# Intra-chunk decay of the SSD scan: negated cumulative sum, with subtraction and exponential fused on the scalar engine

A Trainium2 kernel in Tile, reviewed for correctness before it was run.

## The reference

~~~python
import math
import jax, jax.numpy as jnp
from jax import lax
import numpy as np
D_MODEL = 1024
BATCH = 1
SEQ = 1024
DEPTH = 1
CHUNK = 64
N_MIXERS = 2
N_SSM_LAYERS = (DEPTH + N_MIXERS - 1) // N_MIXERS
N_ATTN_LAYERS = DEPTH // N_MIXERS
SSM_EXPAND = 2
SSM_D_INNER = SSM_EXPAND * D_MODEL
SSM_HEAD_DIM = 64
SSM_HEADS = SSM_D_INNER // SSM_HEAD_DIM
SSM_GROUPS = 8
SSM_HPG = SSM_HEADS // SSM_GROUPS
SSM_STATE = 128
SSM_CONV = 4
SSM_CONV_DIM = SSM_D_INNER + 2 * SSM_GROUPS * SSM_STATE
SSM_IN_DIM = SSM_D_INNER + SSM_CONV_DIM + SSM_HEADS
DIFF_HEAD_DIM = 64
DIFF_HEADS = D_MODEL // (2 * DIFF_HEAD_DIM)
DIFF_V_DIM = 2 * DIFF_HEAD_DIM
Q_BLOCK = 128
FF_DIM = 4 * D_MODEL
DEEPNORM_ALPHA = (2 * DEPTH) ** 0.25
DEEPNORM_BETA = (8 * DEPTH) ** -0.25
EPS = 1e-5
kernel_name = "hybrid_ssd_diffattn_deepnorm_adaln"
def layer_norm(x, g, b):
    xf = x.astype(jnp.float32)
    mu = jnp.mean(xf, axis=-1, keepdims=True)
    xc = xf - mu
    var = jnp.mean(xc * xc, axis=-1, keepdims=True)
    y = xc * lax.rsqrt(var + EPS) * g.astype(jnp.float32) + b.astype(jnp.float32)
    return y.astype(x.dtype)
def causal_depthwise_conv(x, w, b):
    k = w[:, None, :].astype(x.dtype)
    y = lax.conv_general_dilated(x, k, window_strides=(1,), padding=[(SSM_CONV - 1, 0)],
                                 dimension_numbers=("NWC", "WIO", "NWC"),
                                 feature_group_count=x.shape[-1])
    return y + b
def ssd_scan(xdt, a, bm, cm):
    bsz, s = xdt.shape[:2]
    nc = s // CHUNK
    X = xdt.reshape(bsz, nc, CHUNK, SSM_GROUPS, SSM_HPG, SSM_HEAD_DIM)
    A = a.reshape(bsz, nc, CHUNK, SSM_GROUPS, SSM_HPG)
    Bc = bm.reshape(bsz, nc, CHUNK, SSM_GROUPS, SSM_STATE)
    Cc = cm.reshape(bsz, nc, CHUNK, SSM_GROUPS, SSM_STATE)
    A_cs = jnp.cumsum(A, axis=2)
    causal = jnp.tril(jnp.ones((CHUNK, CHUNK), dtype=bool))[:, :, None, None]
    seg = A_cs[:, :, :, None] - A_cs[:, :, None, :]
    decay = jnp.exp(jnp.where(causal, seg, -jnp.inf))
    cb = jnp.einsum('bclgn,bcsgn->bclsg', Cc, Bc)
    y_diag = jnp.einsum('bclsgr,bcsgrp->bclgrp', cb[..., None] * decay, X)
    decay_states = jnp.exp(A_cs[:, :, -1:] - A_cs)
    states = jnp.einsum('bclgn,bclgrp->bcgrpn', Bc, X * decay_states[..., None])
    chunk_decay = jnp.exp(A_cs[:, :, -1])
    def step(h, inp):
        s_c, d_c = inp
        return d_c[..., None, None] * h + s_c, h
    h0 = jnp.zeros_like(states[:, 0])
    _, prev = lax.scan(step, h0, (jnp.moveaxis(states, 1, 0), jnp.moveaxis(chunk_decay, 1, 0)))
    prev = jnp.moveaxis(prev, 0, 1)
    y_off = jnp.einsum('bclgn,bcgrpn->bclgrp', Cc, prev) * jnp.exp(A_cs)[..., None]
    return (y_diag + y_off).reshape(bsz, s, SSM_GROUPS, SSM_HPG, SSM_HEAD_DIM)
def gated_rmsnorm(y, z, w):
    bsz, s, _ = y.shape
    g = (y.astype(jnp.float32) * jax.nn.silu(z.astype(jnp.float32)))
    g = g.reshape(bsz, s, SSM_GROUPS, SSM_D_INNER // SSM_GROUPS)
    g = g * lax.rsqrt(jnp.mean(g * g, axis=-1, keepdims=True) + EPS)
    return (g.reshape(bsz, s, SSM_D_INNER) * w.astype(jnp.float32)).astype(z.dtype)
def ssd_mixer(u, w_in, conv_w, conv_b, dt_bias, a_log, d_skip, norm_w, w_out):
    bsz, s, _ = u.shape
    zxbcdt = u @ w_in
    z = zxbcdt[..., :SSM_D_INNER]
    xbc = zxbcdt[..., SSM_D_INNER:SSM_D_INNER + SSM_CONV_DIM]
    dt = zxbcdt[..., SSM_D_INNER + SSM_CONV_DIM:]
    xbc = jax.nn.silu(causal_depthwise_conv(xbc, conv_w, conv_b))
    xs = xbc[..., :SSM_D_INNER].reshape(bsz, s, SSM_GROUPS, SSM_HPG, SSM_HEAD_DIM)
    bm = xbc[..., SSM_D_INNER:SSM_D_INNER + SSM_GROUPS * SSM_STATE].reshape(bsz, s, SSM_GROUPS, SSM_STATE)
    cm = xbc[..., SSM_D_INNER + SSM_GROUPS * SSM_STATE:].reshape(bsz, s, SSM_GROUPS, SSM_STATE)
    dt = jax.nn.softplus(dt.astype(jnp.float32) + dt_bias.astype(jnp.float32))
    dt = dt.reshape(bsz, s, SSM_GROUPS, SSM_HPG)
    a = -jnp.exp(a_log.astype(jnp.float32)).reshape(SSM_GROUPS, SSM_HPG)
    y = ssd_scan(xs * dt[..., None], dt * a, bm, cm)
    y = y + d_skip.reshape(SSM_GROUPS, SSM_HPG)[:, :, None] * xs
    y = gated_rmsnorm(y.reshape(bsz, s, SSM_D_INNER).astype(u.dtype), z, norm_w)
    return y @ w_out
def diff_attention(u, w_qkv, lq1, lk1, lq2, lk2, subln_w, w_out, lambda_init):
    bsz, s, _ = u.shape
    qkv = u @ w_qkv
    q = qkv[..., :D_MODEL].reshape(bsz, s, DIFF_HEADS, 2, DIFF_HEAD_DIM).transpose(0, 2, 3, 1, 4)
    k = qkv[..., D_MODEL:2 * D_MODEL].reshape(bsz, s, DIFF_HEADS, 2, DIFF_HEAD_DIM).transpose(0, 2, 3, 1, 4)
    v = qkv[..., 2 * D_MODEL:].reshape(bsz, s, DIFF_HEADS, DIFF_V_DIM).transpose(0, 2, 1, 3)
    lam = (jnp.exp(jnp.sum(lq1.astype(jnp.float32) * lk1.astype(jnp.float32)))
           - jnp.exp(jnp.sum(lq2.astype(jnp.float32) * lk2.astype(jnp.float32))) + lambda_init)
    scale = DIFF_HEAD_DIM ** -0.5
    nq = s // Q_BLOCK
    qb = q.reshape(bsz, DIFF_HEADS, 2, nq, Q_BLOCK, DIFF_HEAD_DIM).transpose(3, 0, 1, 2, 4, 5)
    key_chunk = jnp.arange(s) // CHUNK
    def block(args):
        q_blk, idx = args
        sc = jnp.einsum('bhiqd,bhikd->bhiqk', q_blk, k).astype(jnp.float32) * scale
        q_chunk = (idx * Q_BLOCK + jnp.arange(Q_BLOCK)) // CHUNK
        mask = key_chunk[None, :] <= q_chunk[:, None]
        p = jax.nn.softmax(jnp.where(mask, sc, -jnp.inf), axis=-1)
        attn = p[:, :, 0] - lam * p[:, :, 1]
        return jnp.einsum('bhqk,bhkv->bhqv', attn.astype(v.dtype), v)
    o = lax.map(block, (qb, jnp.arange(nq)))
    o = o.transpose(1, 2, 0, 3, 4).reshape(bsz, DIFF_HEADS, s, DIFF_V_DIM).astype(jnp.float32)
    o = o * lax.rsqrt(jnp.mean(o * o, axis=-1, keepdims=True) + EPS)
    o = o * subln_w.astype(jnp.float32) * (1.0 - lambda_init)
    o = o.transpose(0, 2, 1, 3).reshape(bsz, s, DIFF_HEADS * DIFF_V_DIM).astype(u.dtype)
    return o @ w_out
def sq_relu_mlp(u, w1, w2):
    h = jax.nn.relu(u @ w1)
    return (h * h) @ w2
def setup_inputs(seed: int = 0) -> dict:
    key = jax.random.key(seed)
    ks = jax.random.split(key, 32)
    f32 = jnp.float32
    def nrm(k, shape, s):
        return s * jax.random.normal(k, shape, f32)
    NS, NA = N_SSM_LAYERS, N_ATTN_LAYERS
    dt0 = jnp.exp(jax.random.uniform(ks[14], (NS, SSM_HEADS), f32, math.log(1e-3), math.log(1e-1)))
    dt_bias = dt0 + jnp.log(-jnp.expm1(-dt0))
    return {
        "x": nrm(ks[0], (BATCH, SEQ, D_MODEL), 1.0),
        "c": nrm(ks[1], (BATCH, D_MODEL), 1.0),
        "ada_w": nrm(ks[2], (DEPTH, D_MODEL, 6 * D_MODEL), 0.5 * D_MODEL ** -0.5),
        "ada_b": nrm(ks[3], (DEPTH, 6 * D_MODEL), 0.02),
        "ln1_g": 1.0 + nrm(ks[4], (DEPTH, D_MODEL), 0.02),
        "ln1_b": nrm(ks[5], (DEPTH, D_MODEL), 0.02),
        "ln2_g": 1.0 + nrm(ks[6], (DEPTH, D_MODEL), 0.02),
        "ln2_b": nrm(ks[7], (DEPTH, D_MODEL), 0.02),
        "mlp_w1": nrm(ks[8], (DEPTH, D_MODEL, FF_DIM), D_MODEL ** -0.5),
        "mlp_w2": nrm(ks[9], (DEPTH, FF_DIM, D_MODEL), DEEPNORM_BETA * FF_DIM ** -0.5),
        "ssm_w_in": nrm(ks[10], (NS, D_MODEL, SSM_IN_DIM), D_MODEL ** -0.5),
        "ssm_conv_w": nrm(ks[11], (NS, SSM_CONV, SSM_CONV_DIM), SSM_CONV ** -0.5),
        "ssm_conv_b": nrm(ks[12], (NS, SSM_CONV_DIM), 0.02),
        "ssm_dt_bias": dt_bias,
        "ssm_a_log": jnp.log(jax.random.uniform(ks[15], (NS, SSM_HEADS), f32, 1.0, 16.0)),
        "ssm_d": 1.0 + nrm(ks[16], (NS, SSM_HEADS), 0.02),
        "ssm_norm_w": 1.0 + nrm(ks[17], (NS, SSM_D_INNER), 0.02),
        "ssm_w_out": nrm(ks[18], (NS, SSM_D_INNER, D_MODEL), DEEPNORM_BETA * SSM_D_INNER ** -0.5),
        "attn_w_qkv": nrm(ks[19], (NA, D_MODEL, 3 * D_MODEL), D_MODEL ** -0.5),
        "attn_lq1": nrm(ks[20], (NA, DIFF_HEAD_DIM), 0.1),
        "attn_lk1": nrm(ks[21], (NA, DIFF_HEAD_DIM), 0.1),
        "attn_lq2": nrm(ks[22], (NA, DIFF_HEAD_DIM), 0.1),
        "attn_lk2": nrm(ks[23], (NA, DIFF_HEAD_DIM), 0.1),
        "attn_subln_w": 1.0 + nrm(ks[24], (NA, DIFF_V_DIM), 0.02),
        "attn_w_out": nrm(ks[25], (NA, D_MODEL, D_MODEL), DEEPNORM_BETA * D_MODEL ** -0.5),
    }
def reference(x, c, ada_w, ada_b, ln1_g, ln1_b, ln2_g, ln2_b, mlp_w1, mlp_w2,
              ssm_w_in, ssm_conv_w, ssm_conv_b, ssm_dt_bias, ssm_a_log, ssm_d,
              ssm_norm_w, ssm_w_out, attn_w_qkv, attn_lq1, attn_lk1, attn_lq2,
              attn_lk2, attn_subln_w, attn_w_out):
    cond = jax.nn.silu(c)
    for i in range(DEPTH):
        mods = (cond @ ada_w[i] + ada_b[i])[:, None, :]
        sh1, sc1, g1, sh2, sc2, g2 = jnp.split(mods, 6, axis=-1)
        h = x * (1 + sc1) + sh1
        j = i // N_MIXERS
        if i % N_MIXERS == 0:
            y = ssd_mixer(h, ssm_w_in[j], ssm_conv_w[j], ssm_conv_b[j], ssm_dt_bias[j],
                          ssm_a_log[j], ssm_d[j], ssm_norm_w[j], ssm_w_out[j])
        else:
            lambda_init = 0.8 - 0.6 * math.exp(-0.3 * i)
            y = diff_attention(h, attn_w_qkv[j], attn_lq1[j], attn_lk1[j], attn_lq2[j],
                               attn_lk2[j], attn_subln_w[j], attn_w_out[j], lambda_init)
        x = layer_norm(DEEPNORM_ALPHA * x + g1 * y, ln1_g[i], ln1_b[i])
        h = x * (1 + sc2) + sh2
        x = layer_norm(DEEPNORM_ALPHA * x + g2 * sq_relu_mlp(h, mlp_w1[i], mlp_w2[i]), ln2_g[i], ln2_b[i])
    return x
_first_inputs = setup_inputs
def setup_inputs(seed=0):
    import zlib
    import numpy as np
    out = dict(_first_inputs(seed))
    spreads = {}
    factors = {'ada_b': 2.981,
     'ln1_g': 7.842,
     'ln1_b': 7.336,
     'ln2_g': 7.484,
     'ln2_b': 7.851,
     'ssm_conv_b': 8.0,
     'ssm_d': 33.29,
     'ssm_norm_w': 27.517}
    for name, (base, spread) in spreads.items():
        noise = np.random.default_rng([zlib.crc32(name.encode()), seed]).standard_normal(out[name].shape)
        drawn = base * np.exp(spread * noise) if base else spread * noise
        out[name] = __import__('jax').numpy.asarray(drawn.astype(out[name].dtype))
    for name, factor in factors.items():
        out[name] = (out[name] * factor).astype(out[name].dtype)
    return out
_narrow_inputs = setup_inputs
def setup_inputs(seed=0):
    out = dict(_narrow_inputs(seed))
    wider = {'ln2_g': 3.01, 'ln2_b': 3.07, 'ssm_dt_bias': 4.31, 'ssm_a_log': 5.21, 'ssm_d': 3.34}
    for name, times in wider.items():
        mean = out[name].mean()
        out[name] = (mean + times * (out[name] - mean)).astype(out[name].dtype)
    return out
_drawn_inputs = setup_inputs
def setup_inputs(seed=0):
    import zlib
    import numpy as np
    out = dict(_drawn_inputs(seed))
    spreads = {}
    factors = {}
    for name, (base, spread) in spreads.items():
        noise = np.random.default_rng([zlib.crc32(name.encode()), seed]).standard_normal(out[name].shape)
        drawn = base * np.exp(spread * noise) if base else spread * noise
        out[name] = __import__('jax').numpy.asarray(drawn.astype(out[name].dtype))
    for name, factor in factors.items():
        out[name] = (out[name] * factor).astype(out[name].dtype)
    return out
~~~

## The kernel before

This version passed the check below.

~~~python
import math
from contextlib import ExitStack
import concourse.bass as bass
import concourse.tile as tile
from concourse import mybir
from concourse.masks import make_identity
from concourse._compat import with_exitstack
F32 = mybir.dt.float32
F32R = mybir.dt.float32r
AF = mybir.ActivationFunctionType
ALU = mybir.AluOpType
PSUM = bass.MemoryType.PSUM
DRAM = bass.MemoryType.DRAM
P = 128
D = 1024
S = 1024
KT = D // P
NG = 8
HPG = 4
NH = 32
HD = 64
DI = 2048
FF = 4096
NF = FF // P
C = 128
NC = S // C
ALPHA = 2.0 ** 0.25
EPS = 1e-5
@with_exitstack
def trunk(ctx: ExitStack, tc: tile.TileContext, a: dict, out: bass.AP):
    nc = tc.nc
    vec, act, pool, pe, sp = nc.vector, nc.scalar, nc.gpsimd, nc.tensor, nc.sync
    dram = ctx.enter_context(tc.tile_pool(name="dram", bufs=1, space=DRAM))
    y_dram = [dram.tile([P, S], F32, name=f"y_dram{k}", tag=f"y_dram{k}") for k in range(DI // P)]
    a_dram = dram.tile([NC * NH, C], F32, name="a_dram")
    con = ctx.enter_context(tc.tile_pool(name="con", bufs=1))
    def const(shape, name, dt=F32):
        return con.tile(shape, dt, name=name, tag=name)
    phA = ExitStack()
    ca = phA.enter_context(tc.tile_pool(name="ca", bufs=1, reuse_waits="tile"))
    def consta(shape, name, dt=F32):
        return ca.tile(shape, dt, name=name, tag=name)
    c_sb = consta([P, KT], "c_sb")
    act.dma_start(c_sb, a["c"])
    adab = consta([P, 6, KT], "adab")
    act.dma_start(adab, a["ada_b_cols"])
    ident = const([P, P], "ident")
    make_identity(nc, ident)
    ones = consta([P, P], "ones")
    vec.memset(ones, 1.0)
    ones_r = consta([P, P], "ones_r", F32R)
    vec.tensor_copy(ones_r, ones)
    triu = consta([P, P], "triu")
    pool.affine_select(triu, ones, pattern=[[1, P]], compare_op=ALU.is_ge, fill=0.0, base=0, channel_multiplier=-1)
    trils = consta([P, P], "trils")
    pool.affine_select(trils, ones, pattern=[[-1, P]], compare_op=ALU.is_ge, fill=0.0, base=-1, channel_multiplier=1)
    ii = consta([P, 2, NH], "ii")
    vec.memset(ii, 0.0)
    for i in range(4):
        rows = slice(i * NH, (i + 1) * NH)
        vec.tensor_copy(ii[rows, i // 2, :], ident[rows, rows])
    eps_c = const([P, 1], "eps_c")
    vec.memset(eps_c, EPS)
    csil = consta([P, KT], "csil")
    act.activation(csil, c_sb, AF.Silu)
    mod2 = const([P, 2, KT], "mod2")
    g1b = const([P, D], "g1b")
    g2b = const([P, D], "g2b")
    ln1c = const([P, 2, KT], "ln1c")
    h2s = const([P, KT], "h2s")
    h2b = const([P, KT], "h2b")
    psm = ctx.enter_context(tc.tile_pool(name="psm", bufs=2, space=PSUM))
    mod1 = consta([P, KT, 2], "mod1")
    convw = consta([P, 32, 4], "convw")
    convb = consta([P, 32], "convb")
    dcol = consta([P, DI // P], "dcol")
    nwcol = consta([P, DI // P], "nwcol")
    dtb = consta([P, NH], "dtb")
    nega = consta([P, NH], "nega")
    dt = consta([P, NC, NH], "dt")
    acs = consta([P, NC, NH], "acs")
    wend = consta([P, NC, NH], "wend")
    dcb = consta([P, NC, NH], "dcb")
    hp = phA.enter_context(tc.tile_pool(name="hp", bufs=1, reuse_waits="tile"))
    hh = hp.tile([P, KT, S], F32R, name="hh", tag="hh")
    hl = hp.tile([P, KT, S], F32R, name="hl", tag="hl")
    wp = phA.enter_context(tc.tile_pool(name="wp", bufs=2, reuse_waits="tile"))
    queue = {}
    def load_behind(dst, src, what="head"):
        with tc.issue_after(queue[what]):
            sp.dma_start(dst, src)
    def high(src, hi, eng):
        return (act.copy if eng is act else eng.tensor_copy)(hi, src)
    def low(src, hi, lo, eng):
        eng.tensor_tensor(lo, src, hi.bitcast(F32), op=ALU.subtract)
    def split(src, hi, lo, e_hi, e_lo):
        high(src, hi, e_hi)
        low(src, hi, lo, e_lo)
    def passes(xh, xl, wh, wl):
        return ((wh, xh), (wl, xh), (wh, xl))
    def load_w(t):
        raw = wp.tile([P, KT, P], F32, name="wraw", tag="wraw", bufs=4)
        load_behind(raw, a["w_in"][t])
        hi = wp.tile([P, KT, P], F32R, name="whi", tag="whi")
        lo = wp.tile([P, KT, P], F32R, name="wlo", tag="wlo")
        split(raw, hi, lo, act, pool)
        return hi, lo
    def proj(t):
        hi, lo = load_w(t)
        ps = psm.tile([P, 2, 512], F32, name="mm", tag="mm")
        for hf in range(2):
            ts = slice(hf * 512, hf * 512 + 512)
            for k in range(KT):
                for i, (w_, x_) in enumerate(((hi, hh), (lo, hh), (hi, hl))):
                    pe.matmul(ps[:, hf, :], lhsT=w_[:, k, :], rhs=x_[:, k, ts],
                              start=(k == 0 and i == 0), stop=(k == KT - 1 and i == 2))
        return ps
    def conv(ps, ct, dst, tmp=None):
        src = ps.rearrange("p a b -> p (a b)")
        if tmp is None:
            act.activation(dst, src, AF.Identity, scale=convw[:, ct, 3:4], bias=convb[:, ct:ct + 1])
        else:
            act.copy(tmp, src)
            src = tmp
            vec.tensor_scalar(dst, src, convw[:, ct, 3:4], convb[:, ct:ct + 1], op0=ALU.mult, op1=ALU.add)
        for j in range(1, 4):
            vec.scalar_tensor_tensor(dst[:, j:S], src[:, 0:S - j], convw[:, ct, 3 - j:4 - j], dst[:, j:S],
                                     op0=ALU.mult, op1=ALU.add)
        act.activation(dst, dst, AF.Silu)
    sbA = ExitStack()
    gp = sbA.enter_context(tc.tile_pool(name="gp", bufs=2, side="right", reuse_waits="tile"))
    hd = ExitStack()
    psh = hd.enter_context(tc.tile_pool(name="psh", bufs=1, space=PSUM))
    hdp = hd.enter_context(tc.tile_pool(name="hdp", bufs=2, reuse_waits="tile"))
    hring = gp.tile([P, 2, S], F32, name="hring", tag="zt", bufs=1)
    hps = [psm.tile([P, 2, 512], F32, name="mm", tag="mm") for _ in range(2)]
    hps.append(psh.tile([P, 2, 512], F32, name="mmh", tag="mmh"))
    pd = psh.tile([4 * NH, 512], F32, name="pd", tag="pd")
    def head_mod(j):
        ada = hdp.tile([P, KT, 2 * P], F32, name="ada", tag="ada", bufs=3)
        for q in range(4 if j == 0 else 1):
            n = 2 if j == 0 else KT
            sp.dma_start(ada[:, q * n:(q + 1) * n, :], a["ada_a"][j][:, q * n:(q + 1) * n, :])
        xt = hdp.tile([P, S], F32, name="xt", tag="xt", bufs=3)
        sp.dma_start(xt, a["xT"][j])
        wr = hdp.tile([P, 3 * P], F32, name="wr", tag="wr")
        queue["head"] = sp.dma_start(wr, a["w_head"][j]).ins
        if j == 2:
            sp.dma_start(convw, a["conv_w"])
            sp.dma_start(convb, a["conv_b"])
        if j == 0:
            wdr = gp.tile([P, KT, NH], F32, name="wdr", tag="Bt")
            sp.dma_start(wdr, a["w_dt"])
            wd = hdp.tile([P, KT, 6 * NH], F32R, name="wd", tag="wd", bufs=1)
            zeros = consta([P, 2 * NH], "zeros")
            vec.memset(zeros, 0.0)
            for q in (0, 4):
                vec.tensor_copy(wd[:, :, q * NH:(q + 2) * NH], zeros.unsqueeze(1).broadcast_to([P, KT, 2 * NH]))
            split(wdr, wd[:, :, 2 * NH:3 * NH], wd[:, :, 3 * NH:4 * NH], vec, vec)
            queue["wd"] = wd
        wh = hdp.tile([P, 3 * P], F32R, name="wh", tag="wh")
        wl = hdp.tile([P, 3 * P], F32R, name="wl", tag="wl")
        split(wr, wh, wl, act, pool)
        acc = hdp.tile([P, 2, 2 * P], F32, name="macc", tag="macc")
        for k in range(KT):
            av_ = acc[:, k % 2, :]
            if k < 2:
                vec.tensor_scalar(av_, ada[:, k, :], csil[:, k:k + 1], None, op0=ALU.mult)
            else:
                vec.scalar_tensor_tensor(av_, ada[:, k, :], csil[:, k:k + 1], av_, op0=ALU.mult, op1=ALU.add)
        pm = psh.tile([P, 2], F32, name="pm", tag="pm")
        parts = 2 if j < 4 else 1
        if parts == 1:
            vec.tensor_tensor(acc[:, 0, :], acc[:, 0, :], acc[:, 1, :], op=ALU.add)
        for i in range(2):
            for q in range(parts):
                mm_ = pe.matmul(pm[:, i:i + 1], lhsT=acc[:, q, i * P:(i + 1) * P], rhs=ones[:, 0:1],
                                start=(q == 0), stop=(q == parts - 1))
        queue["pm"] = mm_.ins
        vec.tensor_scalar(mod1[:, j, 0:1], pm[:, 0:1], adab[:, 1, j:j + 1], 1.0, op0=ALU.add, op1=ALU.add)
        vec.tensor_scalar(mod1[:, j, 1:2], pm[:, 1:2], adab[:, 0, j:j + 1], None, op0=ALU.add)
        hf32 = hring[:, j % 2, :]
        act.activation(hh[:, j, :], xt, AF.Identity, scale=mod1[:, j, 0:1], bias=mod1[:, j, 1:2])
        act.activation(hf32, xt, AF.Identity, scale=mod1[:, j, 0:1], bias=mod1[:, j, 1:2])
        low(hf32, hh[:, j, :], hl[:, j, :], vec if j % 2 == 0 or j == KT - 1 else pool)
        return wh, wl
    def head_mm(j, w, lo):
        wh, wl = w
        wd = queue["wd"]
        for n in range(3):
            for hf in range(2):
                ts = slice(hf * 512, hf * 512 + 512)
                for w_, x_ in (((wh, hl), ) if lo else ((wh, hh), (wl, hh))):
                    pe.matmul(hps[n][:, hf, :], lhsT=w_[:, n * P:(n + 1) * P], rhs=x_[:, j, ts],
                              start=(j == 0 and w_ is wh and not lo), stop=(j == KT - 1 and lo))
        for hf in range(2):
            pe.matmul(pd, lhsT=wd[:, j, (2 - 2 * hf) * NH:(6 - 2 * hf) * NH],
                      rhs=(hl if lo else hh)[:, j, hf * 512:hf * 512 + 512],
                      start=(j == 0 and not lo and hf == 0), stop=(j == KT - 1 and lo and hf == 1))
    w = head_mod(0)
    for j in range(KT):
        head_mm(j, w, False)
        nxt = head_mod(j + 1) if j + 1 < KT else None
        with tc.issue_after(queue["pm"]):
            head_mm(j, w, True)
        w = nxt
    load_behind(dcol[0:64, :], a["ssm_d"][0:1, :].partition_broadcast(64).squeeze(1))
    load_behind(dcol[64:128, :], a["ssm_d"][1:2, :].partition_broadcast(64).squeeze(1))
    load_behind(nwcol, a["norm_w"])
    sp.dma_start(dtb, a["dt_bias"].partition_broadcast(P).squeeze(1))
    sp.dma_start(nega, a["a_log"].partition_broadcast(P).squeeze(1))
    load_behind(ln1c, a["ln1_cols"])
    def new_group():
        return dict(
            B=gp.tile([P, S], F32, name="Bt", tag="Bt"),
            C=gp.tile([P, S], F32, name="Ct", tag="Ct"),
            x=gp.tile([P, 2, S], F32, name="xs", tag="xs"),
            y=[None, None],
        )
    groups = [new_group()]
    for ps, ct, dst in zip(hps, (16, 24, 0), (groups[0]["B"], groups[0]["C"], groups[0]["x"][:, 0, :])):
        conv(ps, ct, dst, hdp.tile([P, S], F32, name="ctmp", tag="ada", bufs=3))
    dtv = hdp.tile([4 * NH, 512], F32, name="dtv", tag="xt", bufs=3)
    act.copy(dtv, pd)
    pdt = psh.tile([P, NC, NH], F32, name="pdt", tag="pm")
    for c in range(NC):
        pe.matmul(pdt[:, c, :], lhsT=dtv[:, (c % 4) * C:(c % 4 + 1) * C], rhs=ii[:, c // 4, :], start=True, stop=True)
    scr = hdp.tile([P, 8, NC, NH], F32, name="scr", tag="ada", bufs=3)
    names = []
    def small(name):
        names.append(name)
        return scr[:, len(names) - 1]
    v = small("v")
    vec.tensor_tensor(v, pdt, dtb.unsqueeze(1).broadcast_to([P, NC, NH]), op=ALU.add)
    e = small("e")
    vec.scalar_tensor_tensor(e, v, -1.0, v, op0=ALU.mult, op1=ALU.max)
    act.activation(e, e, AF.Exp, scale=-1.0)
    den = small("den")
    vec.tensor_scalar(den, e, 2.0, None, op0=ALU.add)
    vec.reciprocal(den, den)
    vec.tensor_tensor(e, e, den, op=ALU.mult)
    s2 = small("s2")
    vec.tensor_tensor(s2, e, e, op=ALU.mult)
    pl = small("pl")
    vec.tensor_scalar(pl, s2, 1.0 / 15.0, None, op0=ALU.mult)
    for q in (13, 11, 9, 7, 5, 3):
        vec.scalar_tensor_tensor(pl, pl, 1.0 / q, s2, op0=ALU.add, op1=ALU.mult)
    vec.scalar_tensor_tensor(pl, pl, 1.0, e, op0=ALU.add, op1=ALU.mult)
    vec.tensor_scalar(v, v, 0.0, None, op0=ALU.max)
    vec.scalar_tensor_tensor(dt, pl, 2.0, v, op0=ALU.mult, op1=ALU.add)
    act.activation(nega, nega, AF.Exp)
    av = small("av")
    vec.scalar_tensor_tensor(av, dt, -1.0, nega.unsqueeze(1).broadcast_to([P, NC, NH]), op0=ALU.mult, op1=ALU.mult)
    avf = av.rearrange("p a b -> p (a b)")
    for lhs, dst, fn in ((triu, acs, AF.Copy), (trils, wend, AF.Exp), (ones, dcb, AF.Exp)):
        pa = psh.tile([P, NC * NH], F32, name="pa", tag="pm")
        pe.matmul(pa, lhsT=lhs, rhs=avf, start=True, stop=True)
        if fn == AF.Copy:
            vec.tensor_copy(dst.rearrange("p a b -> p (a b)"), pa)
        else:
            act.activation(dst.rearrange("p a b -> p (a b)"), pa, fn)
    acsf = acs.rearrange("p a b -> p (a b)")
    pat = psh.tile([P, 2, P], F32, name="pat", tag="pm")
    for i in range(2):
        pe.transpose(pat[:, i, :], acsf[:, i * P:(i + 1) * P], identity=ident)
    at = scr[:, 7].rearrange("p a b -> p (a b)").rearrange("p (i l) -> p i l", i=2)
    vec.tensor_copy(at, pat)
    sp.dma_start(a_dram.rearrange("(i p) l -> p i l", p=P), at)
    hd.close()
    ssp = sbA.enter_context(tc.tile_pool(name="ssp", bufs=2, reuse_waits="tile"))
    pss = sbA.enter_context(tc.tile_pool(name="pss", bufs=1, space=PSUM, reuse_waits="tile"))
    def ssd_chunk(g, c):
        G = groups[g]
        ts = slice(c * C, (c + 1) * C)
        hs = slice(g * HPG, (g + 1) * HPG)
        last = c == NC - 1
        if c % 4 == 0:
            G["y"][c // 4] = ssp.tile([P, 2, 512], F32, name="y", tag="y", bufs=3)
        yt = G["y"][c // 4]
        ar = ssp.tile([P, HPG, C], F32, name="ar", tag="ar")
        r0 = c * NH + g * HPG
        sp.dma_start(ar, a_dram[r0:r0 + HPG, :].partition_broadcast(P))
        px = pss.tile([P, 512], F32, name="px", tag="px")
        pe.transpose(px[:, 0:P], G["x"][:, 0, ts], identity=ident)
        pe.transpose(px[:, P:2 * P], G["x"][:, 1, ts], identity=ident)
        if not last:
            pe.transpose(px[:, 2 * P:3 * P], G["B"][:, ts], identity=ident)
        pe.matmul(px[:, 3 * P:4 * P], lhsT=G["B"][:, ts], rhs=G["C"][:, ts], start=True, stop=True)
        X = ssp.tile([P, HPG, HD], F32, name="X", tag="X")
        vec.tensor_tensor(X, px[:, 0:2 * P].rearrange("p (h d) -> p h d", h=HPG),
                          dt[:, c, hs].unsqueeze(2).broadcast_to([P, HPG, HD]), op=ALU.mult)
        cbm = ssp.tile([P, C], F32, name="cbm", tag="cbm")
        vec.tensor_tensor(cbm, px[:, 3 * P:4 * P], triu, op=ALU.mult)
        if not last:
            bt = ssp.tile([P, P], F32, name="bt", tag="bt")
            vec.tensor_copy(bt, px[:, 2 * P:3 * P])
            xd = ssp.tile([P, HPG, HD], F32, name="xd", tag="xd")
            vec.tensor_tensor(xd, X, wend[:, c, hs].unsqueeze(2).broadcast_to([P, HPG, HD]), op=ALU.mult)
        dec = ssp.tile([P, HPG, C], F32, name="dec", tag="dec")
        for h in range(HPG):
            vec.tensor_scalar(dec[:, h, :], ar[:, h, :], acs[:, c, g * HPG + h:g * HPG + h + 1], 0.0,
                              op0=ALU.subtract, op1=ALU.min)
        act.activation(dec, dec, AF.Exp)
        vec.tensor_tensor(dec, dec, cbm.unsqueeze(1).broadcast_to([P, HPG, C]), op=ALU.mult)
        if c > 0:
            ea = ssp.tile([P, HPG, C], F32, name="ea", tag="ea")
            act.activation(ea, ar, AF.Exp)
            pool.tensor_tensor(ea, ea, G["C"][:, ts].unsqueeze(1).broadcast_to([P, HPG, C]), op=ALU.mult)
        py = pss.tile([P, 2, C], F32, name="py", tag="py")
        H = G.get("H")
        for j in range(2):
            for i in range(2):
                h = 2 * j + i
                pe.matmul(py[i * HD:(i + 1) * HD, j, :], lhsT=X[:, h, :], rhs=dec[:, h, :],
                          start=True, stop=(c == 0))
            if c > 0:
                for i in range(2):
                    h = 2 * j + i
                    pe.matmul(py[i * HD:(i + 1) * HD, j, :], lhsT=H[:, h, :], rhs=ea[:, h, :],
                              start=False, stop=True)
        for j in range(2):
            o = (c % 4) * C
            vec.scalar_tensor_tensor(yt[:, j, o:o + C], G["x"][:, j, ts], dcol[:, 2 * g + j:2 * g + j + 1],
                                     py[:, j, :], op0=ALU.mult, op1=ALU.add)
        if not last:
            pst = pss.tile([P, HPG, HD], F32, name="pst", tag="pst")
            pe.matmul(pst.rearrange("p h d -> p (h d)"), lhsT=bt, rhs=xd.rearrange("p h d -> p (h d)"),
                      start=True, stop=True)
            hn = ssp.tile([P, HPG, HD], F32, name="hn", tag="hn")
            if c == 0:
                vec.tensor_copy(hn, pst)
            else:
                vec.tensor_tensor(hn, H, dcb[:, c, hs].unsqueeze(2).broadcast_to([P, HPG, HD]), op=ALU.mult)
                vec.tensor_tensor(hn, hn, pst, op=ALU.add)
            G["H"] = hn
    def gate(g, T):
        G = groups[g]
        yt = G["y"][T]
        ts = slice(T * 512, T * 512 + 512)
        gt = yt
        pool.tensor_tensor(gt, yt, G["z"][:, :, ts], op=ALU.mult)
        s0 = ssp.tile([P, 512], F32, name="s0", tag="s0")
        s1 = ssp.tile([P, 512], F32, name="s1", tag="s1")
        act.activation(s0, gt[:, 0, :], AF.Square)
        sq = act.activation(s1, gt[:, 1, :], AF.Square)
        with tc.issue_after(sq.ins):
            act.preload_act_table_set("natural_log_exp_and_others")
        vec.tensor_tensor(s0, s0, s1, op=ALU.add)
        sh = ssp.tile([P, 512], F32R, name="sh", tag="sh")
        sl = ssp.tile([P, 512], F32R, name="sl", tag="sl")
        split(s0, sh, sl, vec, vec)
        pr = pss.tile([P, 512], F32, name="pr", tag="pr")
        pe.matmul(pr, lhsT=ones_r, rhs=sh, start=True, stop=False)
        pe.matmul(pr, lhsT=ones_r, rhs=sl, start=False, stop=True)
        m = ssp.tile([P, 512], F32, name="m", tag="s1")
        vec.tensor_scalar(m, pr, 1.0 / 256.0, EPS, op0=ALU.mult, op1=ALU.add)
        r = ssp.tile([P, 512], F32, name="r", tag="sl")
        act.activation(r, m, AF.Ln)
        act.activation(r, r, AF.Exp, scale=-0.5)
        q = ssp.tile([P, 512], F32, name="q", tag="s0")
        act.activation(q, r, AF.Square)
        vec.tensor_tensor(q, m, q, op=ALU.mult)
        vec.scalar_tensor_tensor(r, q, 3.0, r, op0=ALU.subtract, op1=ALU.mult)
        for j in range(2):
            vec.scalar_tensor_tensor(gt[:, j, :], gt[:, j, :], nwcol[:, 2 * g + j:2 * g + j + 1], r,
                                     op0=ALU.mult, op1=ALU.mult)
            sp.dma_start(y_dram[2 * g + j][:, ts], gt[:, j, :])
    def mods_block(b):
        acc = ssp.tile([P, 512], F32, name="mac", tag="mac", bufs=1)
        for kq in range(4):
            ad = ssp.tile([P, 2, 512], F32, name="adr", tag="adr", bufs=1)
            sp.dma_start(ad, a["ada_r"][b, kq])
            for i in range(2):
                k = kq * 2 + i
                if k == 0:
                    vec.tensor_scalar(acc, ad[:, 0, :], csil[:, 0:1], None, op0=ALU.mult)
                else:
                    vec.scalar_tensor_tensor(acc, ad[:, i, :], csil[:, k:k + 1], acc, op0=ALU.mult, op1=ALU.add)
        pm = pss.tile([P, 512], F32, name="pmr", tag="pr")
        if b < 4:
            for i in range(4):
                pe.matmul(pm[:, i:i + 1], lhsT=acc[:, i * P:(i + 1) * P], rhs=ones[:, 0:1], start=True, stop=True)
            w, o = b // 2, (b % 2) * 4
            vec.tensor_tensor(mod2[:, w, o:o + 4], pm[:, 0:4], adab[:, 3 + w, o:o + 4], op=ALU.add)
        else:
            pe.matmul(pm, lhsT=ones, rhs=acc, start=True, stop=True)
            dst = (g1b if b < 6 else g2b)[:, (b % 2) * 512:(b % 2) * 512 + 512]
            vec.tensor_tensor(dst, pm, dst, op=ALU.add)
    load_behind(g1b, a["ada_b_rows"][0:1, :].partition_broadcast(P).squeeze(1))
    load_behind(g2b, a["ada_b_rows"][1:2, :].partition_broadcast(P).squeeze(1))
    vec.tensor_scalar(nwcol, nwcol, -0.5, None, op0=ALU.mult)
    def emit_z(g, j):
        if j == 0:
            groups[g]["z"] = gp.tile([P, 2, S], F32, name="zt", tag="zt", bufs=1)
        ps = proj(2 * g + j)
        act.activation(groups[g]["z"][:, j, :], ps.rearrange("p a b -> p (a b)"), AF.Silu)
    work = []
    def pop(n):
        for _ in range(min(n, len(work))):
            work.pop(0)()
    debt = 0.0
    slots = []
    for g in range(NG):
        slots += [("B", g, 0), ("C", g, 0), ("x", g, 0), ("x", g, 1)]
        if g > 0:
            slots += [("z", g - 1, 0), ("z", g - 1, 1)]
    slots += [("z", NG - 1, 0), ("z", NG - 1, 1)]
    slots = slots[3:]
    for n, (kind, g, j) in enumerate(slots):
        if kind == "B":
            groups.append(new_group())
        if kind == "z":
            emit_z(g, j)
            if j == 1:
                work += [lambda g=g: gate(g, 0), lambda g=g: gate(g, 1)]
        else:
            base = {"B": 32 + g, "C": 40 + g, "x": 16 + 2 * g + j}[kind]
            ps = proj(base)
            conv(ps, base - 16, groups[g]["x"][:, j, :] if kind == "x" else groups[g][kind])
            if kind == "x" and j == 1:
                work += [lambda g=g, c=c: ssd_chunk(g, c) for c in range(NC)]
        if n % 5 == 0 and n // 5 < 8:
            mods_block(n // 5)
        debt += 2.0 if g == NG - 1 else 10.0 / 6.0
        pop(int(debt))
        debt -= int(debt)
    pop(len(work))
    sbA_close = sbA.close
    sbA_close()
    phA.close()
    ps2 = ctx.enter_context(tc.tile_pool(name="ps2", bufs=2, space=PSUM, reuse_waits="tile"))
    per = ctx.enter_context(tc.tile_pool(name="per", bufs=1, side="right", reuse_waits="tile"))
    h2h = per.tile([P, KT, S], F32R, name="h2h", tag="h2h")
    h2l = per.tile([P, KT, S], F32R, name="h2l", tag="h2l")
    res = per.tile([P, NC, D], F32, name="res", tag="res")
    def rstd_of(pl_, var, n, nm):
        m = pl_.tile([P, n], F32, name="rm" + nm, tag="rm" + nm)
        vec.tensor_scalar(m, var, EPS, None, op0=ALU.add)
        r = pl_.tile([P, n], F32, name="rr" + nm, tag="rr" + nm)
        act.activation(r, m, AF.Ln)
        act.activation(r, r, AF.Exp, scale=-0.5)
        q = pl_.tile([P, n], F32, name="rq" + nm, tag="rq" + nm)
        vec.tensor_tensor(q, r, r, op=ALU.mult)
        vec.tensor_tensor(q, q, m, op=ALU.mult)
        vec.tensor_scalar(q, q, -0.5, 1.5, op0=ALU.mult, op1=ALU.add)
        vec.tensor_tensor(r, r, q, op=ALU.mult)
        return r
    lnp = ctx.enter_context(tc.tile_pool(name="lnp", bufs=1, reuse_waits="tile"))
    lg = lnp.tile([P, D], F32, name="lg", tag="lg")
    lbb = lnp.tile([P, D], F32, name="lbb", tag="lbb")
    ob = ExitStack()
    ob_pool = ob.enter_context(tc.tile_pool(name="ob", bufs=2, side="right", reuse_waits="tile"))
    yp0 = ExitStack()
    yp0_pool = yp0.enter_context(tc.tile_pool(name="yp0", bufs=1, reuse_waits="tile"))
    vec.scalar_tensor_tensor(h2s, mod2[:, 1, :], 1.0, ln1c[:, 0, :], op0=ALU.add, op1=ALU.mult)
    vec.scalar_tensor_tensor(h2b, mod2[:, 1, :], 1.0, ln1c[:, 1, :], op0=ALU.add, op1=ALU.mult)
    vec.tensor_tensor(h2b, h2b, mod2[:, 0, :], op=ALU.add)
    def ln1(T, sts):
        mv = lnp.tile([P, 4, 2], F32, name="mv", tag="mv")
        for t in range(4):
            vec.bn_aggr(mv[:, t, :], sts[t].rearrange("p a b -> p (a b)"))
        r = rstd_of(lnp, mv[:, :, 1], 4, "1")
        for t in range(4):
            row = res[:, T * 4 + t, :]
            vec.tensor_scalar(row, row, mv[:, t, 0:1], r[:, t:t + 1], op0=ALU.subtract, op1=ALU.mult)
        ts = slice(T * 512, T * 512 + 512)
        for k in range(KT):
            if k % 2 == 0:
                pt = ps2.tile([P, 2, 512], F32, name="mm2", tag="mm2")
            for t in range(4):
                pe.transpose(pt[:, k % 2, t * P:(t + 1) * P], res[:, T * 4 + t, k * P:(k + 1) * P], identity=ident)
            h2 = lnp.tile([P, 512], F32, name="h2", tag="h2", bufs=2)
            act.activation(h2, pt[:, k % 2, :], AF.Identity, scale=h2s[:, k:k + 1], bias=h2b[:, k:k + 1])
            queue["h2"] = high(h2, h2h[:, k, ts], vec).ins
            low(h2, h2h[:, k, ts], h2l[:, k, ts], vec if k % 2 == 0 else pool)
    def residual(T):
        for t in range(4):
            row = res[:, T * 4 + t, :]
            vec.tensor_tensor(row, row, lg, op=ALU.mult)
            vec.tensor_tensor(row, row, lbb, op=ALU.add)
    KL = 2
    def y_tiles(T, k, yp):
        if T == 1 and k < KT:
            return h2h[:, k, 512:1024], h2l[:, k, 512:1024]
        return [yp.tile([P, 512], F32R, name=f"y{i}_{k}", tag=f"y{i}_{k}") for i in range(2)]
    def out_pass(T, Dh, yt, yp, sts):
        ds_ = slice(Dh * 512, Dh * 512 + 512)
        po = [psm.tile([P, 2, 512], F32, name="mm", tag="mm") if Dh == 0 else
              ps2.tile([P, 2, 512], F32, name="mm2", tag="mm2") for _ in range(2)]
        ws = []
        for k in range(16):
            wr = ob_pool.tile([P, 512], F32, name="owr", tag="owr", bufs=3)
            queue["w"] = sp.dma_start(wr, a["w_out"][k][:, ds_]).ins
            if Dh == 0:
                yr = ob_pool.tile([P, 512], F32, name="yr", tag="yr")
                sp.dma_start(yr, y_dram[k][:, T * 512:T * 512 + 512])
            wh = ob_pool.tile([P, 512], F32R, name="owh", tag="owh", bufs=3)
            wl = ob_pool.tile([P, 512], F32R, name="owl", tag="owl", bufs=3)
            hi_eng = vec if T == 0 and Dh == 0 and k < 3 else act
            if T == 1 and Dh == 1:
                vec.tensor_tensor(wr, wr, g1b[:, ds_], op=ALU.mult)
            high(wr, wh, hi_eng)
            if Dh == 0:
                yt.append(y_tiles(T, k, yp))
                first = high(yr, yt[k][0], hi_eng)
            if hi_eng is vec:
                with tc.issue_after(first.ins):
                    low(wr, wh, wl, vec)
            else:
                low(wr, wh, wl, pool)
            if Dh == 0:
                low(yr, yt[k][0], yt[k][1], vec)
            ws.append((wh, wl))
            ks = [k] if k < 16 - KL else range(16 - KL, 16) if k == 15 else []
            for t in range(4):
                sl = slice(t * P, (t + 1) * P)
                for k_ in ks:
                    (wh_, wl_), (yh_, yl_) = ws[k_], yt[k_]
                    for i, (l_, r_) in enumerate(((yh_, wh_), (yh_, wl_), (yl_, wh_))):
                        pe.matmul(po[t // 2][:, t % 2, :], lhsT=l_[:, sl], rhs=r_,
                                  start=(k_ == 0 and i == 0), stop=(k_ == 15 and i == 2))
            if Dh == 0 and k % 4 == 0:
                t = T * 4 + k // 4
                load_behind(res[:, t, :], a["x"][t], "w")
        for t in range(4):
            tm = po[t // 2][:, t % 2, :]
            if not (T == 1 and Dh == 1):
                tm = ob_pool.tile([P, 512], F32, name="tm", tag="tm", bufs=2)
                vec.tensor_tensor(tm, po[t // 2][:, t % 2, :], g1b[:, ds_], op=ALU.mult)
            row = res[:, T * 4 + t, ds_]
            vec.scalar_tensor_tensor(row, row, ALPHA, tm, op0=ALU.mult, op1=ALU.add)
            if Dh == 0:
                sts.append(lnp.tile([P, 2, 6], F32, name="st1", tag="st1", bufs=8))
            vec.bn_stats(sts[t][:, Dh, :], row)
    yt, sts = [], []
    out_pass(0, 0, yt, yp0_pool, sts)
    out_pass(0, 1, yt, yp0_pool, sts)
    load_behind(lg, a["ln_rows"][0:1, :].partition_broadcast(P).squeeze(1), "w")
    load_behind(lbb, a["ln_rows"][1:2, :].partition_broadcast(P).squeeze(1), "w")
    vec.tensor_scalar(lg, lg, ALPHA, None, op0=ALU.mult)
    vec.tensor_scalar(lbb, lbb, ALPHA, None, op0=ALU.mult)
    yp0.close()
    mpa = ctx.enter_context(tc.tile_pool(name="mpa", bufs=2, reuse_waits="tile"))
    def load1(f):
        w1r = mpa.tile([P, KT, P], F32, name="w1r", tag="w1r")
        sp.dma_start(w1r, a["w1"][f])
        wh = mpa.tile([P, KT, P], F32R, name="w1h", tag="w1h")
        wl = mpa.tile([P, KT, P], F32R, name="w1l", tag="w1l")
        split(w1r, wh, wl, act, pool)
        return wh, wl
    ln1(0, sts)
    residual(0)
    with tc.tile_pool(name="yp1", bufs=1, reuse_waits="tile") as yp1:
        yt, sts = [], []
        out_pass(1, 0, yt, yp1, sts)
        w1s = [load1(0), load1(1)]
        out_pass(1, 1, yt, yp1, sts)
    ob.close()
    mp = ctx.enter_context(tc.tile_pool(name="mp", bufs=2, reuse_waits="tile"))
    u = {}
    w2 = {}
    def load2(f, eng=vec):
        w2r = mp.tile([P, D], F32, name="w2r", tag="w2r")
        sp.dma_start(w2r, a["w2"][f])
        eng.tensor_tensor(w2r, w2r, g2b, op=ALU.mult)
        if f < NF - 1:
            w2h = mp.tile([P, D], F32R, name="w2h", tag="w2h", bufs=3)
            w2l = mp.tile([P, D], F32R, name="w2l", tag="w2l", bufs=3)
        else:
            w2h = mpa.tile([P, D], F32R, name="w1h", tag="w1h")
            w2l = mpa.tile([P, D], F32R, name="w1l", tag="w1l")
        split(w2r, w2h, w2l, act, pool)
        w2[f] = (w2h, w2l)
    def up(f, w1, halves):
        wh, wl = w1
        n = len(halves)
        ps = psm.tile([P, 2, 512], F32, name="mm", tag="mm")
        for hf in halves:
            ts = slice(hf * 512, hf * 512 + 512)
            for k in range(KT):
                for i, (w_, x_) in enumerate(((wh, h2h), (wl, h2h), (wh, h2l))):
                    pe.matmul(ps[:, hf, :], lhsT=w_[:, k, :], rhs=x_[:, k, ts],
                              start=(k == 0 and i == 0), stop=(k == KT - 1 and i == 2))
        if halves[0] == 0:
            pl_, tg = (mp, ("uh", "ul")) if f < NF - 1 else (mpa, ("w1h", "w1l"))
            u[f] = [pl_.tile([P, S], F32R, name=t_, tag=t_, bufs=3 if f < NF - 1 else 2) for t_ in tg]
        r = mp.tile([P, S], F32, name="r", tag="r")
        cs = slice(halves[0] * 512, halves[-1] * 512 + 512)
        act.activation(r[:, cs], ps[:, halves[0]:halves[-1] + 1, :].rearrange("p a b -> p (a b)"), AF.Relu)
        early = halves == (0,)
        if early:
            act.activation(r[:, cs], r[:, cs], AF.Square)
        else:
            vec.tensor_tensor(r[:, cs], r[:, cs], r[:, cs], op=ALU.mult)
        split(r[:, cs], u[f][0][:, cs], u[f][1][:, cs], act, pool if early else vec)
    def down(fs, toks, final=False):
        for t in toks:
            sl = slice(t * P, (t + 1) * P)
            po = ps2.tile([P, 2, 512], F32, name="mm2", tag="mm2")
            last = final and t == NC - 1
            pos = [po[:, 0, :], (ps2.tile([P, 2, 512], F32, name="mm2", tag="mm2") if last else po)[:, 1, :]]
            row = res[:, t, :]
            steps = [(f, Dh) for f in fs for Dh in range(2)]
            if last:
                steps.sort(key=lambda s_: s_[1])
            if final:
                st = mp.tile([P, 2, 6], F32, name="st2", tag="st2")
            for f, Dh in steps:
                (uh, ul), (w2h, w2l) = u[f], w2[f]
                ds_ = slice(Dh * 512, Dh * 512 + 512)
                for i, (l_, r_) in enumerate(((uh, w2h), (uh, w2l), (ul, w2h))):
                    pe.matmul(pos[Dh], lhsT=l_[:, sl], rhs=r_[:, ds_],
                              start=(f == fs[0] and i == 0), stop=(f == fs[-1] and i == 2))
                if last and f == fs[-1]:
                    vec.tensor_tensor(row[:, ds_], row[:, ds_], pos[Dh], op=ALU.add)
                    vec.bn_stats(st[:, Dh, :], row[:, ds_])
            if not last:
                vec.tensor_tensor(row, row, po.rearrange("p a b -> p (a b)"), op=ALU.add)
            if final:
                if not last:
                    for i in range(2):
                        vec.bn_stats(st[:, i, :], row[:, i * 512:(i + 1) * 512])
                mv = mp.tile([P, 2], F32, name="mv2", tag="mv2")
                vec.bn_aggr(mv, st.rearrange("p a b -> p (a b)"))
                r = rstd_of(mp, mv[:, 1:2], 1, "2")
                parts = [slice(0, 512), slice(512, D)] if last else [slice(0, D)]
                if t % 2 == 0 and t < 6:
                    mr = mp.tile([P, 1], F32, name="mr", tag="mr")
                    vec.scalar_tensor_tensor(mr, mv[:, 0:1], -1.0, r, op0=ALU.mult, op1=ALU.mult)
                    act.activation(row, row, AF.Identity, scale=r, bias=mr)
                    pool.tensor_tensor(row, row, lg, op=ALU.mult)
                    pool.tensor_tensor(row, row, lbb, op=ALU.add)
                    sp.dma_start(out[t], row)
                elif t < 6:
                    vec.scalar_tensor_tensor(row, row, mv[:, 0:1], lg, op0=ALU.subtract, op1=ALU.mult)
                    act.activation(row, row, AF.Copy, scale=r)
                    pool.tensor_tensor(row, row, lbb, op=ALU.add)
                    sp.dma_start(out[t], row)
                else:
                    for q in parts:
                        vec.scalar_tensor_tensor(row[:, q], row[:, q], mv[:, 0:1], lg[:, q],
                                                 op0=ALU.subtract, op1=ALU.mult)
                    for q in parts:
                        vec.scalar_tensor_tensor(row[:, q], row[:, q], r, lbb[:, q], op0=ALU.mult, op1=ALU.add)
                        sp.dma_start(out[t][:, q], row[:, q])
    def load(f):
        w = load1(f)
        load2(f)
        return w
    both, lo4, hi4 = (0, 1), range(4), range(4, 8)
    ln1(1, sts)
    load2(0, pool)
    load2(1, pool)
    up(0, w1s[0], (0,))
    up(1, w1s[1], (0,))
    down((0, 1), lo4)
    up(0, w1s[0], (1,))
    up(1, w1s[1], (1,))
    residual(1)
    sp.dma_start(lg, a["ln_rows"][2:3, :].partition_broadcast(P).squeeze(1))
    sp.dma_start(lbb, a["ln_rows"][3:4, :].partition_broadcast(P).squeeze(1))
    up(2, load(2), both)
    down((0, 1), hi4)
    for f in range(3, NF):
        up(f, load(f), both)
        if f % 2 == 0 and f < NF - 2:
            down((f - 2, f - 1), range(NC))
    down((NF - 4, NF - 3, NF - 2, NF - 1), range(NC), final=True)
def kernel(**inputs):
    import numpy as np
    import concourse.bacc as _bacc
    import concourse.tile as _tile
    from concourse import mybir as _mybir
    from concourse.bass_utils import run_bass_kernel_spmd as _run
    g = {k: np.asarray(v) for k, v in inputs.items()}
    x = g["x"][0]
    ada_w, ada_b = g["ada_w"][0], g["ada_b"][0].reshape(6, D)
    aw = ada_w.reshape(KT, P, 6, D)
    ada_a = aw[:, :, [1, 0], :].reshape(KT, P, 2, KT, P).transpose(3, 1, 0, 2, 4).reshape(KT, P, KT, 2 * P)
    ada_r = aw[:, :, [3, 4, 2, 5], :].reshape(4, 2, P, 8, 512).transpose(3, 0, 2, 1, 4)
    w_in = g["ssm_w_in"][0]
    wt = w_in[:, :6144].reshape(KT, P, 48, P).transpose(2, 1, 0, 3)
    arrays = {
        "xT": x.T.reshape(KT, P, S),
        "x": x.reshape(NC, P, D),
        "c": g["c"][0].reshape(KT, P).T,
        "ada_a": ada_a,
        "ada_r": ada_r,
        "ada_b_cols": ada_b.reshape(6, KT, P).transpose(2, 0, 1),
        "ada_b_rows": ada_b[[2, 5]],
        "w_in": wt,
        "w_head": wt[[32, 40, 16]].transpose(2, 1, 0, 3).reshape(KT, P, 3 * P),
        "w_dt": w_in[:, 6144:].reshape(KT, P, NH).transpose(1, 0, 2),
        "conv_w": g["ssm_conv_w"][0].reshape(4, 32, P).transpose(2, 1, 0),
        "conv_b": g["ssm_conv_b"][0].reshape(32, P).T,
        "ssm_d": g["ssm_d"][0].reshape(16, 2).T,
        "norm_w": g["ssm_norm_w"][0].reshape(16, P).T,
        "dt_bias": g["ssm_dt_bias"][0].reshape(1, NH),
        "a_log": g["ssm_a_log"][0].reshape(1, NH),
        "w_out": g["ssm_w_out"][0].reshape(16, P, D),
        "ln1_cols": np.stack([g["ln1_g"][0], g["ln1_b"][0]]).reshape(2, KT, P).transpose(2, 0, 1),
        "ln_rows": np.stack([g["ln1_g"][0], g["ln1_b"][0], g["ln2_g"][0], g["ln2_b"][0]]),
        "w1": g["mlp_w1"][0].reshape(KT, P, NF, P).transpose(2, 1, 0, 3),
        "w2": g["mlp_w2"][0].reshape(NF, P, D),
    }
    nc = _bacc.Bacc("TRN2", target_bir_lowering=False, num_devices=1)
    feeds, aps = {}, {}
    for name, arr in arrays.items():
        arr = np.ascontiguousarray(arr)
        feeds[f"in_{name}_dram"] = arr
        aps[name] = nc.dram_tensor(f"in_{name}_dram", arr.shape, _mybir.dt.from_np(arr.dtype), kind="ExternalInput").ap()
    out = nc.dram_tensor("out_0_dram", (NC, P, D), F32, kind="ExternalOutput").ap()
    with _tile.TileContext(nc, schedule_with_timeline_sim=True) as tc:
        trunk(tc, aps, out)
    r = _run(nc, [feeds], core_ids=[0])
    return r.results[0]["out_0_dram"].reshape(1, S, D)
~~~

## The change

The decay matrix of each SSD chunk took four vector-engine subtract-and-clamp operations, one exponential and one multiply. This version stores the negated cumulative sum `nacs`, so that the scalar engine can form the difference inside the activation, with `scale=-1.0` and the per-partition `nacs` column as bias. The clamp moves into the multiply by the masked C·B product, as a minimum with 1.0 in one `scalar_tensor_tensor`. The aim is to take four vector operations per chunk off a busy engine without changing the result.

~~~diff
--- before.py
+++ after.py
@@ -77,9 +77,9 @@
     nwcol = consta([P, DI // P], "nwcol")
     dtb = consta([P, NH], "dtb")
     nega = consta([P, NH], "nega")
     dt = consta([P, NC, NH], "dt")
-    acs = consta([P, NC, NH], "acs")
+    nacs = consta([P, NC, NH], "nacs")
     wend = consta([P, NC, NH], "wend")
     dcb = consta([P, NC, NH], "dcb")
     hp = phA.enter_context(tc.tile_pool(name="hp", bufs=1, reuse_waits="tile"))
     hh = hp.tile([P, KT, S], F32R, name="hh", tag="hh")
@@ -251,16 +251,16 @@
     act.activation(nega, nega, AF.Exp)
     av = small("av")
     vec.scalar_tensor_tensor(av, dt, -1.0, nega.unsqueeze(1).broadcast_to([P, NC, NH]), op0=ALU.mult, op1=ALU.mult)
     avf = av.rearrange("p a b -> p (a b)")
-    for lhs, dst, fn in ((triu, acs, AF.Copy), (trils, wend, AF.Exp), (ones, dcb, AF.Exp)):
+    for lhs, dst, fn in ((triu, nacs, AF.Copy), (trils, wend, AF.Exp), (ones, dcb, AF.Exp)):
         pa = psh.tile([P, NC * NH], F32, name="pa", tag="pm")
         pe.matmul(pa, lhsT=lhs, rhs=avf, start=True, stop=True)
         if fn == AF.Copy:
-            vec.tensor_copy(dst.rearrange("p a b -> p (a b)"), pa)
+            vec.tensor_scalar(dst.rearrange("p a b -> p (a b)"), pa, -1.0, None, op0=ALU.mult)
         else:
             act.activation(dst.rearrange("p a b -> p (a b)"), pa, fn)
-    acsf = acs.rearrange("p a b -> p (a b)")
+    acsf = nacs.rearrange("p a b -> p (a b)")
     pat = psh.tile([P, 2, P], F32, name="pat", tag="pm")
     for i in range(2):
         pe.transpose(pat[:, i, :], acsf[:, i * P:(i + 1) * P], identity=ident)
     at = scr[:, 7].rearrange("p a b -> p (a b)").rearrange("p (i l) -> p i l", i=2)
@@ -297,15 +297,13 @@
             xd = ssp.tile([P, HPG, HD], F32, name="xd", tag="xd")
             vec.tensor_tensor(xd, X, wend[:, c, hs].unsqueeze(2).broadcast_to([P, HPG, HD]), op=ALU.mult)
         dec = ssp.tile([P, HPG, C], F32, name="dec", tag="dec")
         for h in range(HPG):
-            vec.tensor_scalar(dec[:, h, :], ar[:, h, :], acs[:, c, g * HPG + h:g * HPG + h + 1], 0.0,
-                              op0=ALU.subtract, op1=ALU.min)
-        act.activation(dec, dec, AF.Exp)
-        vec.tensor_tensor(dec, dec, cbm.unsqueeze(1).broadcast_to([P, HPG, C]), op=ALU.mult)
+            act.activation(dec[:, h, :], ar[:, h, :], AF.Exp, scale=-1.0, bias=nacs[:, c, g * HPG + h:g * HPG + h + 1])
+        vec.scalar_tensor_tensor(dec, dec, 1.0, cbm.unsqueeze(1).broadcast_to([P, HPG, C]), op0=ALU.min, op1=ALU.mult)
         if c > 0:
             ea = ssp.tile([P, HPG, C], F32, name="ea", tag="ea")
-            act.activation(ea, ar, AF.Exp)
+            act.activation(ea, ar, AF.Exp, scale=-1.0)
             pool.tensor_tensor(ea, ea, G["C"][:, ts].unsqueeze(1).broadcast_to([P, HPG, C]), op=ALU.mult)
         py = pss.tile([P, 2, C], F32, name="py", tag="py")
         H = G.get("H")
         for j in range(2):
~~~

## The check

The check is the build for the chip, then a run in the instruction-level simulator with its race detector on. The run must end, and the outputs must be finite and agree with the reference within bounds. The ways it can end:

A. it passes
B. a data race: two accesses to the same memory (SBUF, PSUM or DRAM) that nothing orders, a PSUM bank conflict among them
C. a semaphore race: a wait that different increments can meet, or an increment or clear that is not ordered with a wait and can change what the wait sees
D. deadlock or hang: instructions wait on each other for ever, whether the build finds the cycle, the simulator stops, or the run times out
E. NaN or inf turns up in an output or on the way
F. wrong values: finite, but they differ from the reference by more than the check allows
G. a read of memory that was never written or still holds another tile's data, or an access out of bounds
H. the build refuses the kernel: no space, an operand or instruction that the hardware rules do not allow, or a check of the builder such as low-precision accumulation
I. the chip stops the program with an error

## The review, before the run

**Signs.** `nacs` is the triu matmul times -1.0, so it holds -A_cs. The PE transposes write it through `at` to `a_dram`, and `ar[s,h,l]` is therefore -A_cs[l]. `act.activation(dec[:, h, :], ar[:, h, :], AF.Exp, scale=-1.0, bias=nacs[...])` gives exp(A_cs[l] - A_cs[s]), the same difference as before. On the diagonal both terms come from the same stored number, so the argument is 0. `ea` uses `scale=-1.0` and gives exp(A_cs[l]), at most 1. `wend` and `dcb` come from `av`, which is untouched. No use of the old `acs` name is left.

**Ordering and space.** `nacs` has the shape and pool of `acs`. `dec` keeps its tag and its two slots. Four ACT writes to disjoint slices of `dec`, one in-place DVE operation and the PE reads are all tracked by Tile. No PSUM tile changes, and no semaphore is written by hand. Slots are first written in the same code order, so no new cycle over slots appears.

**Operands.** A `[P,1]` bias column is already used in `conv`. `scalar_tensor_tensor` with a broadcast in1 is already used for `av`. `tensor_scalar` from PSUM with one tensor input is legal. The new operations do not add a table set, since Exp was already used here.

**Numerics: the doubtful place.** The old code clamped the argument first: `op0=ALU.subtract, op1=ALU.min` with 0.0, then Exp. The new code applies Exp to the whole 128×128 square, and clamps the result. For l < s, the half that `triu` masks, A_cs[l] - A_cs[s] is positive, because A_cs decreases along the chunk. fp32 exp overflows above about 88.7.

How large the argument gets follows from `setup_inputs`. `ssm_a_log` is log U(1,16), mean about 1.96, with deviations stretched by 5.21, so it reaches about 1.96 + 5.21·0.81 ≈ 6.2. The decay rate then reaches about 490. `ssm_dt_bias` has mean about -4.6 and half-range 2.3, stretched by 4.31, so it runs from about -14.5 to 5.3. At the top of that range dt is about 5.

Extremes are not needed. A head with u = 12 has a_log ≈ 4.7 and rate ≈ 111. With an average bias, dt is about 0.018. Over 128 tokens the sum is 128·0.018·111 ≈ 256, well above 88.7. About a quarter of heads have u > 12, so several of the 32 should overflow, on every chunk. A head near both upper ends reaches exponents in the hundreds of thousands.

So Exp writes +inf into the masked corner of `dec`. The next instruction, `op0=ALU.min, op1=ALU.mult` with 1.0, turns inf into 1.0, and `cbm` is exactly 0 there, giving 0. Arithmetically the final `dec` is right and no inf·0 is formed. The output would be finite and correct if infinities were allowed in transit.

The question is whether the run tolerates a non-finite value written to SBUF between the two instructions. A simulator that tests each instruction's result for finiteness stops at the first overflowing head. The passing version never produces inf: every other Exp has an argument at or below 0 by construction, so its pass is no evidence of tolerance. The place that deserves least trust is the unclamped Exp into `dec`. If infinities are tolerated, the change passes.

**Precision.** The activation's affine is a single fused multiply-add (the Trainium skill, "ScalarE: Activation LUTs"). The difference is thus rounded once, as with the DVE subtract, and unmasked entries should not get worse.

Chances: A 0.32, B 0.01, C 0.005, D 0.015, E 0.61, F 0.02, G 0.005, H 0.01, I 0.005.

Forecast: E

## The result

The version produced NaN or inf.

~~~text
NonfiniteError: dt.float32@ar_1364_set+384:[[512, 128], [1, 128]]_acted has 8128 nonfinite elements, 49.609375%
~~~

## The repair

A later version passed the same check. Against the failing version:

~~~diff
--- before.py
+++ after.py
@@ -78,7 +78,7 @@
     dtb = consta([P, NH], "dtb")
     nega = consta([P, NH], "nega")
     dt = consta([P, NC, NH], "dt")
-    nacs = consta([P, NC, NH], "nacs")
+    acs = consta([P, NC, NH], "acs")
     wend = consta([P, NC, NH], "wend")
     dcb = consta([P, NC, NH], "dcb")
     hp = phA.enter_context(tc.tile_pool(name="hp", bufs=1, reuse_waits="tile"))
@@ -252,14 +252,14 @@
     av = small("av")
     vec.scalar_tensor_tensor(av, dt, -1.0, nega.unsqueeze(1).broadcast_to([P, NC, NH]), op0=ALU.mult, op1=ALU.mult)
     avf = av.rearrange("p a b -> p (a b)")
-    for lhs, dst, fn in ((triu, nacs, AF.Copy), (trils, wend, AF.Exp), (ones, dcb, AF.Exp)):
+    for lhs, dst, fn in ((triu, acs, AF.Copy), (trils, wend, AF.Exp), (ones, dcb, AF.Exp)):
         pa = psh.tile([P, NC * NH], F32, name="pa", tag="pm")
         pe.matmul(pa, lhsT=lhs, rhs=avf, start=True, stop=True)
         if fn == AF.Copy:
-            vec.tensor_scalar(dst.rearrange("p a b -> p (a b)"), pa, -1.0, None, op0=ALU.mult)
+            vec.tensor_copy(dst.rearrange("p a b -> p (a b)"), pa)
         else:
             act.activation(dst.rearrange("p a b -> p (a b)"), pa, fn)
-    acsf = nacs.rearrange("p a b -> p (a b)")
+    acsf = acs.rearrange("p a b -> p (a b)")
     pat = psh.tile([P, 2, P], F32, name="pat", tag="pm")
     for i in range(2):
         pe.transpose(pat[:, i, :], acsf[:, i * P:(i + 1) * P], identity=ident)
@@ -298,11 +298,12 @@
             vec.tensor_tensor(xd, X, wend[:, c, hs].unsqueeze(2).broadcast_to([P, HPG, HD]), op=ALU.mult)
         dec = ssp.tile([P, HPG, C], F32, name="dec", tag="dec")
         for h in range(HPG):
-            act.activation(dec[:, h, :], ar[:, h, :], AF.Exp, scale=-1.0, bias=nacs[:, c, g * HPG + h:g * HPG + h + 1])
-        vec.scalar_tensor_tensor(dec, dec, 1.0, cbm.unsqueeze(1).broadcast_to([P, HPG, C]), op0=ALU.min, op1=ALU.mult)
+            act.activation(dec[:, h, :], ar[:, h, :], AF.Relu, scale=-1.0, bias=acs[:, c, g * HPG + h:g * HPG + h + 1])
+        act.activation(dec, dec, AF.Exp, scale=-1.0)
+        vec.tensor_tensor(dec, dec, cbm.unsqueeze(1).broadcast_to([P, HPG, C]), op=ALU.mult)
         if c > 0:
             ea = ssp.tile([P, HPG, C], F32, name="ea", tag="ea")
-            act.activation(ea, ar, AF.Exp, scale=-1.0)
+            act.activation(ea, ar, AF.Exp)
             pool.tensor_tensor(ea, ea, G["C"][:, ts].unsqueeze(1).broadcast_to([P, HPG, C]), op=ALU.mult)
         py = pss.tile([P, 2, C], F32, name="py", tag="py")
         H = G.get("H")
~~~

## Why

The fault is one line, together with the clamp that moved behind it: `act.activation(dec[:, h, :], ar[:, h, :], AF.Exp, scale=-1.0, bias=nacs[...])`. It takes the exponential of A_cs[l] - A_cs[s] for the whole 128×128 square. The passing version clamped that difference to at most 0 first, with `op0=ALU.subtract, op1=ALU.min`, and only then called Exp.

A_cs falls along the chunk, because `av` is minus dt times a positive rate. `triu` keeps l >= s. In the other half, l < s, the difference is positive. fp32 exp overflows above about 88.7, so steep heads give inf there.

The message fits in each part:

- **The operand.** `ar_1364_set+384:[[512, 128], [1, 128]]` is 128 partitions of pitch 512 = HPG·C, with 128 columns from offset 384 = 3·C. That is `ar[:, 3, :]`, the fourth head of some group. The suffix `_acted` points to the activation's result on that input.
- **The count.** 8128 = 128·127/2 out of 16384, which is 49.609375%. That is exactly one strict triangle, and the diagonal is finite.
- **The head.** Since the whole triangle overflowed, even neighbouring tokens differ by more than about 88.7. So dt times rate exceeds 88.7 at nearly every step. The inputs allow it: the stretched `ssm_a_log` reaches a rate of about 490, and dt above roughly 0.18 is then enough.

The count alone does not say which triangle overflowed, since both have 8128 elements. The signs in the code say it is the masked one: `ar` holds -A_cs[l], `scale=-1.0` turns it back, and the bias is -A_cs[s].

The later minimum, `scalar_tensor_tensor(dec, dec, 1.0, ... op0=ALU.min, op1=ALU.mult)`, comes one instruction too late. On paper it turns inf into 1.0, and `cbm` is 0 there, so the final `dec` would be right. The run stopped at the activation, so this is not run.

The repair computes `AF.Relu` with `scale=-1.0` and bias `acs`, that is max(A_cs[s] - A_cs[l], 0), and then `act.activation(dec, dec, AF.Exp, scale=-1.0)`. The exponent is therefore min(A_cs[l] - A_cs[s], 0) and never positive. This is the old clamp in another form, placed before Exp again. It cures the overflow at its source rather than hiding it.

The return from `nacs` to `acs` does not remove the fault by itself. Relu needs +A_cs[s] as its bias, so the column has to be stored with that sign. The `tensor_copy`, the `acsf` line and the dropped `scale=-1.0` in `ea` follow from that sign. With the sign restored but the Exp of A_cs[l] - A_cs[s] still unclamped, the same half would overflow (not run). Replacing the min-multiply with `tensor_tensor` only drops a clamp that has become needless.

The evidence does not settle which group and chunk stopped the run, how many other heads overflow, or whether the output would have met the bounds had the run gone on.

## On a chip

Only the checker is shown to object. By the code's arithmetic the masked entries become min(inf, 1.0)·0 = 0, so the output would probably be unharmed, but this is not run on a chip. The skill pages state neither what ScalarE's Exp writes for a finite input past overflow nor what VectorE's minimum does with inf.

## The review in hindsight

The review was right, and the deciding step was to look at the masked half separately: "The new code applies Exp to the whole 128×128 square, and clamps the result." It then took the size of the exponent from `setup_inputs` instead of assuming mild decay, and asked whether inf between two instructions is tolerated. The tool's 8128 elements match its remark that heads near both upper ends overflow far beyond the limit.

There is one real flaw. "every other Exp has an argument at or below 0 by construction" is false. `act.activation(nega, nega, AF.Exp)` takes `a_log` itself, up to about 6.2. The reciprocal square roots take `scale=-0.5` of a logarithm that can be negative. Those arguments are bounded by the data or by EPS and cannot overflow, so the conclusion stands, but the reason given was too broad.

## What to carry to other kernels

When a clamp moves from before an exponential to after it, evaluate the exponential over every element the instruction touches, including the part a mask later multiplies by zero. Take the range from how the inputs are drawn, and compare it with about 88.7 for fp32. A later minimum and a zero mask may give the right final value, yet this simulator stopped the run at the activation whose result was not finite. To save vector work, clamp on the scalar engine first, as the repair does with Relu before Exp.
